# A change to a kernel

A Trainium2 kernel in Tile for eight cores. Each change is traced through the code before it is run; then its result is given, and at the end why.

## The inputs

From the reference program:

~~~python
D_MODEL = 1024
BATCH = 1
SEQ = 128
DEPTH = 2
DEC_BATCH = 1
DEC_SEQ = 512
PAST_LEN = 128
GRID_W = 64
N_MIXERS = 2
N_CONV_LAYERS = (DEPTH + 1) // 2
N_SSD_LAYERS = DEPTH // 2
CONV_WIDTH = 2 * D_MODEL
CONV_K = 31
SSD_INNER = 2 * D_MODEL
SSD_HEAD_DIM = 64
SSD_HEADS = SSD_INNER // SSD_HEAD_DIM
SSD_GROUPS = 4
D_STATE = 128
SSD_CONV_K = 5
CHUNK = 128
XBC_DIM = SSD_INNER + 2 * SSD_GROUPS * D_STATE
SSD_PROJ_DIM = SSD_INNER + XBC_DIM + 2 * SSD_HEADS
EPS = 1e-6
kernel_name = 'conv_ssd_hybrid_diffusion_step'
_drawn_inputs = setup_float32
def setup_float32(seed: int = 0) -> dict:
    key = jax.random.key(0)
    ks = jax.random.split(key, 32)
    f32 = jnp.float32
    nc, ns = N_CONV_LAYERS, N_SSD_LAYERS
    def nrm(k, shape, s):
        return jax.random.normal(k, shape, f32) * s
    def dt_bias(k):
        dt = jnp.exp(jax.random.uniform(k, (ns, SSD_HEADS), f32, math.log(1e-3), math.log(1e-1)))
        return dt + jnp.log(-jnp.expm1(-dt))
    state_shape = (DEC_BATCH, ns, SSD_HEADS, SSD_HEAD_DIM, D_STATE)
    return {
        'x_prompt': nrm(ks[0], (BATCH, SEQ, D_MODEL), 1.0),
        'x_sample': nrm(ks[1], (DEC_BATCH, DEC_SEQ, D_MODEL), 1.0),
        'state_fwd': nrm(ks[2], state_shape, 0.5),
        'state_bwd': nrm(ks[3], state_shape, 0.5),
        'c': nrm(ks[4], (DEC_BATCH, D_MODEL), 1.0),
        'c_ctx': nrm(ks[5], (D_MODEL,), 1.0),
        'ada_w': nrm(ks[6], (DEPTH, D_MODEL, 3 * D_MODEL), 0.5 * D_MODEL ** -0.5),
        'ada_b': nrm(ks[7], (DEPTH, 3 * D_MODEL), 0.02),
        'norm_g': 1.0 + nrm(ks[8], (DEPTH, D_MODEL), 0.1),
        'conv_w_in': nrm(ks[9], (nc, D_MODEL, 3 * CONV_WIDTH), D_MODEL ** -0.5),
        'conv_b_in': nrm(ks[10], (nc, 3 * CONV_WIDTH), 0.02),
        'conv_w_dw': nrm(ks[11], (nc, CONV_K, CONV_WIDTH), CONV_K ** -0.5),
        'conv_b_dw': nrm(ks[12], (nc, CONV_WIDTH), 0.02),
        'conv_ln_g': 1.0 + nrm(ks[13], (nc, CONV_WIDTH), 0.1),
        'conv_ln_b': nrm(ks[14], (nc, CONV_WIDTH), 0.02),
        'conv_w_out': nrm(ks[15], (nc, CONV_WIDTH, D_MODEL), CONV_WIDTH ** -0.5),
        'ssd_w_in': nrm(ks[16], (ns, D_MODEL, SSD_PROJ_DIM), D_MODEL ** -0.5),
        'ssd_w_conv': nrm(ks[17], (ns, SSD_CONV_K, XBC_DIM), SSD_CONV_K ** -0.5),
        'ssd_b_conv': nrm(ks[18], (ns, XBC_DIM), 0.02),
        'ssd_dt_bias_f': dt_bias(ks[19]),
        'ssd_dt_bias_b': dt_bias(ks[20]),
        'ssd_a_log_f': jnp.log(jax.random.uniform(ks[21], (ns, SSD_HEADS), f32, 1.0, 16.0)),
        'ssd_a_log_b': jnp.log(jax.random.uniform(ks[22], (ns, SSD_HEADS), f32, 1.0, 16.0)),
        'ssd_d': 1.0 + nrm(ks[23], (ns, SSD_HEADS), 0.1),
        'ssd_norm_g': 1.0 + nrm(ks[24], (ns, SSD_INNER), 0.1),
        'ssd_w_out': nrm(ks[25], (ns, SSD_INNER, D_MODEL), SSD_INNER ** -0.5),
        'final_norm_g': 1.0 + nrm(ks[26], (D_MODEL,), 0.1),
    }
def setup_float32(seed=0):
    import zlib
    import numpy as np
    out = dict(_drawn_inputs(seed))
    spreads = {}
    factors = {'conv_b_in': 8.0, 'conv_b_dw': 6.715, 'conv_ln_b': 8.0, 'ssd_d': 5.682}
    for name, (base, spread) in spreads.items():
        noise = np.random.default_rng([zlib.crc32(name.encode()), seed]).standard_normal(out[name].shape)
        drawn = base * np.exp(spread * noise) if base else spread * noise
        out[name] = jnp.asarray(drawn.astype(out[name].dtype))
    for name, factor in factors.items():
        out[name] = (out[name] * factor).astype(out[name].dtype)
    return out
def setup_inputs():
    return {k: jnp.asarray(v).astype(jnp.bfloat16) for k, v in setup_float32(0).items()}
~~~

## The kernel

This version passes the check below.

~~~python
import concourse.bass as bass
import concourse.tile as tile
from concourse import mybir
from concourse.masks import make_identity
BF = mybir.dt.bfloat16
F32 = mybir.dt.float32
A = mybir.ActivationFunctionType
O = mybir.AluOpType
RG = [list(range(8))]
EPS = 1e-6
ALL = ("core_a", "core_b", "hbm")
NEG = -30000.0
def input_shard_spec():
    return {"ada_w": (None, None, ALL), "ada_b": (None, ALL)}
def kernel(tc, ins, outs):
    with tc.sbuf_pool(name="sb", bufs=1) as sb, \
         tc.sbuf_pool(name="wk", bufs=2) as wk, \
         tc.psum_pool(name="ps", bufs=1) as pp:
        with tc.manual_schedule():
            _body(tc, ins, outs, sb, wk, pp)
def _body(tc, ins, outs, sb, wk, pp):
    nc = tc.nc
    V, S, G, T = nc.vector, nc.scalar, nc.gpsimd, nc.tensor
    pid = nc.partition_id()
    grp = pid // 2
    ld = nc.sync.dma_start
    def t_(name, shape, dt=BF, tag=None):
        return sb.tile(shape, dt, name=name, tag=tag or name)
    def bg(dt=F32):
        return pp.tile([128, 512], F32, name="bg", tag="bg", bufs=4)
    def sm():
        return pp.tile([128, 512], F32, name="sm", tag="sm", bufs=2)
    def tp(dt=BF):
        return pp.tile([128, 1024 if dt == BF else 512], dt, name="tpb" if dt == BF else "tpf", tag="tp", bufs=2)
    def gate(dma, *prev):
        for p in prev:
            tc.add_manual_dep(dma.ins, p.ins.name,
                              mybir.DependencyInfo(mybir.DependencyClass.Sync, mybir.DependencyReason.DATA), reason="order")
        return dma
    def pk(ap):
        return ap.rearrange("(k p) n -> p k n", p=128)
    def bc(ap, shape):
        return ap.unsqueeze(2).to_broadcast(shape)
    def flat(ap):
        return ap.rearrange("p a b -> p (a b)")
    cond = t_("cond", [128, 2, 8])
    ld(out=cond[:, 0, :], in_=ins["c_ctx"].rearrange("(p k) -> p k", k=8))
    ld(out=cond[:, 1, :], in_=ins["c"][0].rearrange("(p k) -> p k", k=8))
    aw = t_("aw", [128, 2, 8, 384], tag="W")
    ld(out=aw[:, 0], in_=ins["ada_w"][0].rearrange("(p k) n -> p k n", k=8))
    adab = t_("adab", [1, 2, 384])
    S.dma_start(out=adab[:], in_=ins["ada_b"][:].unsqueeze(0))
    vr = t_("vr", [56, 128])
    vr0 = t_("vr0", [16, 128])
    S.dma_start(out=vr0[:], in_=ins["norm_g"].rearrange("l (k p) -> (l k) p", p=128))
    xs_ = t_("xs_", [128, 4, 1024], tag="D")
    xp_ = t_("xp_", [128, 1024])
    for i in range(4):
        ld(out=xs_[:, i], in_=ins["x_sample"][0, 128 * i:128 * i + 128])
    ld(out=xp_[:], in_=ins["x_prompt"][0])
    wm = t_("wm", [128, 512])
    V.memset(wm[:], 0.0)
    epst = t_("epst", [128, 1], F32)
    V.memset(epst[:], EPS)
    mhalf = t_("mhalf", [128, 1], F32)
    V.memset(mhalf[:], -0.5)
    idb = t_("idb", [128, 128])
    make_identity(nc, idb[:])
    ones = t_("ones", [128, 128])
    V.memset(ones[:], 1.0)
    onescale = {}
    for n in (512, 1024, 2048):
        onescale[n] = t_(f"on{n}", [128, 128])
        V.memset(onescale[n][:], 1.0 / n)
    S.preload_act_table(A.Sigmoid)
    def warm(n):
        w = tp(F32)
        for _ in range(n):
            T.matmul(w[:], lhsT=wm[:, 0:128], rhs=wm[:], start=True, stop=True)
    warm(10)
    sc_ = t_("sc_", [128, 8, 2])
    sg_ = t_("sg_", [128, 2, 8])
    S.activation(out=sg_[:], in_=cond[:], func=A.Sigmoid)
    V.tensor_tensor(out=sc_[:].rearrange("p k c -> p c k"), in0=cond[:], in1=sg_[:], op=O.mult)
    vpad = [t_(f"vpad{t}", [128, 920]) for t in range(2)]
    stk = [t_(f"stk{t}", [128, 4, 916]) for t in range(2)]
    for t in range(2):
        G.memset(vpad[t][:], 0.0)
    x31 = t_("x31", [32, 256])
    G.memset(x31[:], 0.0)
    onesf = t_("onesf", [128, 128], F32)
    G.memset(onesf[:], 1.0)
    triF = t_("triF", [128, 128], F32)
    triB = t_("triB", [128, 128], F32)
    G.affine_select(out=triF[:], in_=onesf[:], compare_op=O.is_ge, fill=0.0, base=0,
                    pattern=[[1, 128]], channel_multiplier=-1)
    G.affine_select(out=triB[:], in_=onesf[:], compare_op=O.is_ge, fill=0.0, base=0,
                    pattern=[[-1, 128]], channel_multiplier=1)
    selS = t_("selS", [80, 192], F32)
    G.memset(selS[:], 0.0)
    G.affine_select(out=selS[:], in_=selS[:], compare_op=O.not_equal, fill=1.0, base=48,
                    pattern=[[-1, 192]], channel_multiplier=1)
    G.memset(selS[0:16], 0.0)
    selP = t_("selP", [16, 8, 16], F32)
    G.tensor_copy(out=selP[:], in_=idb[0:16, 0:16][:, None, :].to_broadcast([16, 8, 16]))
    m16 = t_("m16", [128, 8], F32)
    G.affine_select(out=m16[:], in_=onesf[:, 0:8], compare_op=O.is_ge, fill=0.0, base=0,
                    pattern=[[-16, 8]], channel_multiplier=1)
    G.affine_select(out=m16[:], in_=m16[:], compare_op=O.is_ge, fill=0.0, base=15,
                    pattern=[[16, 8]], channel_multiplier=-1)
    negm = t_("negm", [128, 4, 128])
    V.tensor_scalar(out=negm[:], in0=triF[:, None, :].to_broadcast([128, 4, 128]),
                    scalar1=-NEG, scalar2=NEG, op0=O.mult, op1=O.add)
    capB = t_("capB", [128, 128])
    V.tensor_scalar(out=capB[:], in0=triB[:], scalar1=1e30, scalar2=NEG, op0=O.mult, op1=O.add)
    oh = t_("oh", [128, 5, 4])
    ohf = oh[:].rearrange("p c h -> p (c h)")
    V.tensor_tensor(out=ohf, in0=idb[:, 0:20], in1=idb[:, 20:40], op=O.add)
    for b in (40, 64, 84, 104):
        V.tensor_tensor(out=ohf, in0=ohf, in1=idb[:, b:b + 20], op=O.add)
    ohh = t_("ohh", [128, 4])
    V.tensor_tensor(out=ohh[:], in0=oh[:, 0], in1=oh[:, 1], op=O.add)
    for c in range(2, 5):
        V.tensor_tensor(out=ohh[:], in0=ohh[:], in1=oh[:, c], op=O.add)
    mskc = t_("mskc", [128, 5], F32)
    V.tensor_tensor(out=mskc[:], in0=oh[:, :, 0], in1=oh[:, :, 1], op=O.add)
    V.tensor_tensor(out=mskc[:], in0=mskc[:], in1=oh[:, :, 2], op=O.add)
    V.tensor_tensor(out=mskc[:], in0=mskc[:], in1=oh[:, :, 3], op=O.add)
    mgr = [t_(f"mgr{l}", [128, 8, 6], F32) for l in range(2)]
    ml = [t_(f"ml{l}", [128, 6], F32) for l in range(2)]
    mg = [t_(f"mg{l}", [128, 2, 24], F32) for l in range(2)]
    za = t_("za", [128, 8, 160])
    va_ = t_("va_", [128, 8, 160])
    def ada(l):
        mp = sm()
        for i in range(3):
            o = mp[:, 2 * i:2 * i + 2]
            for k in range(8):
                T.matmul(o, lhsT=aw[:, l, k, 128 * i:128 * i + 128], rhs=sc_[:, k, :], start=k == 0, stop=False)
            T.matmul(o, lhsT=adab[0:1, l, 128 * i:128 * i + 128], rhs=ones[0:1, 0:2], start=False, stop=True)
        return V.tensor_copy(out=ml[l][:].rearrange("p (c i) -> p c i", c=2), in_=mp[:, 0:6].rearrange("p (i c) -> p c i", c=2))
    gm = t_("gm", [128, 2, 2, 8], F32)
    ngT = t_("ngT", [128, 72], F32)
    def modulation(l):
        V.tensor_copy(out=mg[l][:].rearrange("p c (r i) -> p c r i", r=8),
                      in_=mgr[l][:].rearrange("p r (c i) -> p c r i", c=2))
        for c in range(2):
            V.scalar_tensor_tensor(out=gm[:, l, c], in0=mg[l][:, c, 8:16], scalar=1.0,
                                   in1=ngT[:, 8 * l:8 * l + 8], op0=O.add, op1=O.mult)
    cc1 = tc.collective(replica_groups=RG, shared_outs=[mgr[0][:], mgr[1][:], za[:], va_[:]], sems=4)
    cc = cc1.__enter__()
    m0d = ada(0)
    inc = cc.remote_dma_broadcast_einops(mgr[0][:], ml[0][:], remote_sem=cc.sems[0], repeat="R p f -> S p R f")
    cc.wait_inc(cc.sems[0], inc, acquire=[mgr[0][:]])
    win = t_("win", [128, 3, 8, 256], tag="A")
    def ldwin(j):
        return ld(out=win[:, j], in_=pk(ins["conv_w_in"][0, :, bass.ds(pid * 256 + j * 2048, 256)]))
    own = bass.ds(pid * 256, 256)
    v7 = t_("v7", [7, 256])
    gate(ldwin(1), m0d)
    ld(out=v7[0:3], in_=ins["conv_b_in"][0].rearrange("(j c) -> j c", j=3)[:, own])
    ldwin(0)
    ld(out=x31[0:31], in_=ins["conv_w_dw"][0, :, own])
    ld(out=v7[3:4], in_=ins["conv_b_dw"][:, own])
    ld(out=v7[4:5], in_=ins["ssd_b_conv"][:, own])
    ld(out=v7[5:6, 0:128], in_=ins["ssd_b_conv"][:, bass.ds(grp * 128 + 2048, 128)])
    ld(out=v7[5:6, 128:256], in_=ins["ssd_b_conv"][:, bass.ds(grp * 128 + 2560, 128)])
    ld(out=v7[6:7].rearrange("o (a b) -> o a b", a=4),
       in_=ins["ssd_d"][:, bass.ds(pid * 4, 4)].unsqueeze(2).to_broadcast([1, 4, 64]))
    ldwin(2)
    ld(out=aw[:, 1], in_=ins["ada_w"][1].rearrange("(p k) n -> p k n", k=8))
    xo = t_("xo", [80, 1024], tag="xoy")
    ld(out=xo[0:16], in_=ins["x_prompt"][0, bass.ds(pid * 16, 16), :])
    ld(out=xo[16:80], in_=ins["x_sample"][0, bass.ds(pid * 64, 64), :])
    ld(out=vr[8:24], in_=ins["conv_ln_g"][0].rearrange("(k p) -> k p", p=128))
    ld(out=vr[24:40], in_=ins["conv_ln_b"][0].rearrange("(k p) -> k p", p=128))
    ld(out=vr[40:56], in_=ins["ssd_norm_g"][0].rearrange("(k p) -> k p", p=128))
    ld(out=vr[0:8], in_=ins["final_norm_g"].rearrange("(k p) -> k p", p=128))
    rows = t_("rows", [1, 2, 64])
    ld(out=rows[:, 0, 0:32], in_=ins["ssd_dt_bias_f"][:])
    ld(out=rows[:, 0, 32:64], in_=ins["ssd_dt_bias_b"][:])
    ld(out=rows[:, 1, 0:32], in_=ins["ssd_a_log_f"][:])
    ld(out=rows[:, 1, 32:64], in_=ins["ssd_a_log_b"][:])
    x5 = t_("x5", [5, 512])
    ld(out=x5[:, 0:256], in_=ins["ssd_w_conv"][0, :, own])
    ld(out=x5[:, 256:384], in_=ins["ssd_w_conv"][0, :, bass.ds(grp * 128 + 2048, 128)])
    ld(out=x5[:, 384:512], in_=ins["ssd_w_conv"][0, :, bass.ds(grp * 128 + 2560, 128)])
    h0 = t_("h0", [128, 2, 2, 128])
    for d, nm in enumerate(("state_fwd", "state_bwd")):
        lh = ld(out=h0[:, d], in_=ins[nm][0, 0, bass.ds(pid * 4, 4)].rearrange("(t h) p n -> (h p) t n", t=2))
    ss = t_("ss", [128, 5, 2], F32)
    rs = t_("rs", [128, 5], F32)
    junk = t_("junk", [128, 1024], tag="E")
    dgx = t_("dgx", [128, 5, 128])
    xt = [xs_[:, c] for c in range(4)] + [xp_[:]]
    tpx = tp()
    T.transpose(tpx[:, 0:16], vr0[:], idb[0:16, 0:16])
    V.tensor_copy(out=ngT[:, 0:16], in_=tpx[:, 0:16])
    for i in range(5):
        S.activation(out=junk[:, 0:512], in_=xt[i][:, 0:512], func=A.Square, accum_out=ss[:, i, 0:1])
        V.scalar_tensor_tensor(out=junk[:, 512:1024], in0=xt[i][:, 512:1024], scalar=1.0, in1=xt[i][:, 512:1024],
                               op0=O.mult, op1=O.mult, accum_out=ss[:, i, 1:2])
        if i in (2, 4):
            b = slice(0, 3) if i == 2 else slice(3, 5)
            V.scalar_tensor_tensor(out=ss[:, b, 0], in0=ss[:, b, 0], scalar=1024.0 * EPS, in1=ss[:, b, 1],
                                   op0=O.add, op1=O.add)
            G.tensor_tensor(out=rs[:, b], in0=ss[:, b, 0], in1=mhalf[:].to_broadcast([128, b.stop - b.start]), op=O.pow)
    for i in range(5):
        if i == 3:
            modulation(0)
        V.tensor_scalar(out=dgx[:, i], in0=idb[:], scalar1=rs[:, i:i + 1], scalar2=32.0, op0=O.mult, op1=O.mult)
    km = t_("km", [128, 4, 128])
    G.tensor_copy(out=km[:], in_=bc(ohh[:], [128, 4, 128]))
    rhs = [t_(f"rhs{d}", [128, 4, 128]) for d in range(2)]
    lhs = t_("lhs", [128, 2, 5, 128])
    for d in range(2):
        G.tensor_copy(out=rhs[d][64:128], in_=km[64:128])
        for c in range(5):
            G.tensor_copy(out=lhs[0:64, d, c], in_=mskc[0:64, c:c + 1].to_broadcast([64, 128]))
    hT = t_("hT", [128, 8, 640], tag="H")
    warm(9)
    gap = tp(F32)
    def xtr(k, pq):
        ps = bg()
        for i in range(4):
            T.matmul(ps[:, 128 * i:128 * i + 128], lhsT=xt[i][:, 128 * k:128 * k + 128], rhs=dgx[:, i], start=True, stop=True)
        T.matmul(pq, lhsT=xt[4][:, 128 * k:128 * k + 128], rhs=dgx[:, 4], start=True, stop=True)
        V.tensor_scalar(out=hT[:, k, 0:128], in0=pq, scalar1=gm[:, 0, 0, k:k + 1],
                        scalar2=mg[0][:, 0, k:k + 1], op0=O.mult, op1=O.add)
        if k % 2 == 0 or k == 7:
            S.activation(out=hT[:, k, 128:640], in_=ps[:], func=A.Identity,
                         scale=gm[:, 0, 1, k:k + 1], bias=mg[0][:, 1, k:k + 1])
        else:
            V.tensor_scalar(out=hT[:, k, 128:640], in0=ps[:], scalar1=gm[:, 0, 1, k:k + 1],
                            scalar2=mg[0][:, 1, k:k + 1], op0=O.mult, op1=O.add)
    def pmm(ps, pq, first, k, lw):
        T.matmul(ps[:], lhsT=lw, rhs=hT[:, k, 128:640], start=k == 0, stop=k == 7)
        T.matmul(pq, lhsT=lw, rhs=hT[:, k, 0:128], start=first, stop=k == 7, skip_group_check=True)
    def wl(j, t, k):
        return win[:, j, k, 128 * t:128 * t + 128]
    pqs = [sm(), sm()]
    g0 = a0 = None
    for k in range(8):
        xtr(k, pqs[k // 4][:, 128 * (k % 4):128 * (k % 4) + 128])
        if k == 2:
            g0, a0 = bg(), bg()
        if k >= 2:
            pmm(g0, gap[:, 0:128], k == 2, k - 2, wl(1, 0, k - 2))
            pmm(a0, gap[:, 128:256], False, k - 2, wl(0, 0, k - 2))
    for k in (6, 7):
        pmm(g0, gap[:, 0:128], False, k, wl(1, 0, k))
        pmm(a0, gap[:, 128:256], False, k, wl(0, 0, k))
    v7q = t_("v7q", [7, 256])
    G.tensor_copy(out=v7q[:].rearrange("r (t j c) -> r t j c", t=2, j=4), in_=v7[:].rearrange("r (t c j) -> r t j c", t=2, j=4))
    v7p = tp()
    for t in range(2):
        T.transpose(v7p[:, 8 * t:8 * t + 7], v7[:, 128 * t:128 * t + 128], idb[0:7, 0:7])
        T.transpose(v7p[:, 16 + 8 * t:16 + 8 * t + 7], v7q[:, 128 * t:128 * t + 128], idb[0:7, 0:7])
    vec = t_("vec", [128, 2, 8], F32)
    V.tensor_copy(out=vec[:, :, 0:7], in_=v7p[:, 0:16].rearrange("p (t j) -> p t j", t=2)[:, :, 0:7])
    V.tensor_copy(out=vec[:, :, 2:4], in_=v7p[:, 16:32].rearrange("p (t j) -> p t j", t=2)[:, :, 2:4])
    stI = t_("stI", [128, 32])
    G.tensor_tensor(out=stI[:], in0=idb[:, 0:32], in1=idb[:, 32:64], op=O.add)
    G.tensor_tensor(out=stI[:], in0=stI[:], in1=idb[:, 64:96], op=O.add)
    G.tensor_tensor(out=stI[:], in0=stI[:], in1=idb[:, 96:128], op=O.add)
    wcp = sm()
    for j in range(8):
        for s in range(4):
            T.matmul(wcp[32 * s:32 * s + 32, 8 * j:8 * j + 8], lhsT=x31[:, 128 * (j // 4) + j % 4:128 * (j // 4) + 128:4],
                     rhs=idb[0:32, s:32:4], start=True, stop=True, tile_position=(0, 32 * s))
    wcol = t_("wcol", [128, 64])
    V.tensor_copy(out=wcol[:], in_=wcp[:, 0:64])
    def srow(ap):
        return ap[:, 0:752].rearrange("p (r x) -> p r x", x=94)[:, :, 15:79]
    def r64(ap):
        return ap.rearrange("p (r x) -> p r x", x=64)
    lastst = {}
    def glu(t, gs, gp, as_, ap_):
        sg = wk.tile([128, 640], BF, name="sg", tag="sg")
        S.activation(out=sg[:, 128:640], in_=gs[:], func=A.Sigmoid, bias=vec[:, t, 1:2])
        S.activation(out=sg[:, 0:128], in_=gp, func=A.Sigmoid, bias=vec[:, t, 1:2])
        V.scalar_tensor_tensor(out=srow(vpad[t]), in0=r64(as_[:]), scalar=vec[:, t, 0:1],
                               in1=r64(sg[:, 128:640]), op0=O.add, op1=O.mult)
        V.scalar_tensor_tensor(out=vpad[t][:, 767:895], in0=ap_, scalar=vec[:, t, 0:1],
                               in1=sg[:, 0:128], op0=O.add, op1=O.mult)
    def stack(t):
        for s in range(4):
            lastst[t] = ld(out=stk[t][32 * s:32 * s + 32, :, :],
                           in_=vpad[t][:, s:s + 916])
    glu(0, g0, gap[:, 0:128], a0, gap[:, 128:256])
    stack(0)
    wp = []
    pieces = []
    wo0 = t_("wo0", [128, 16, 1024], tag="wo")
    def ldwo(dst, src, i, n=2, conv=False):
        blk = src[128 * n * i:128 * n * (i + 1)]
        if not conv:
            return ld(out=dst[:, n * i:n * i + n], in_=blk.rearrange("(k p) n -> p k n", p=128))
        for j in range(4):
            d = ld(out=dst[32 * j:32 * j + 32, n * i:n * i + n],
                   in_=blk.rearrange("(k c j) n -> j c k n", c=32, j=4)[j])
            pieces.append(d)
        return d
    def wo0piece(i, *prev):
        n0 = len(pieces)
        ldwo(wo0, ins["conv_w_out"][0], i, n=4, conv=True)
        for d in pieces[n0:]:
            gate(d, *prev)
        wp.append(d)
    wo0piece(0)
    w0 = t_("w0", [128, 64, 32])
    for h in range(2):
        V.tensor_tensor(out=w0[:, 32 * h:32 * h + 32], in0=bc(wcol[:, 32 * h:32 * h + 32], [128, 32, 32]),
                        in1=stI[:, None, :].to_broadcast([128, 32, 32]), op=O.mult)
    dg = t_("dg", [128, 4, 5, 128])
    wps = tp()
    for t in range(4):
        T.transpose(wps[:, 6 * t:6 * t + 5], x5[:, 128 * t:128 * t + 128], idb[0:5, 0:5])
    wc5 = t_("wc5", [128, 24], F32)
    for t in range(4):
        V.tensor_copy(out=wc5[:, 6 * t:6 * t + 5], in_=wps[:, 6 * t:6 * t + 5])
    def mkdg(t):
        for j in range(5):
            V.tensor_scalar(out=dg[:, t, j], in0=idb[:], scalar1=wc5[:, 6 * t + j:6 * t + j + 1], scalar2=None, op0=O.mult)
    mkdg(2)
    wzp = t_("wzp", [128, 8, 256], tag="E")
    G.tensor_copy(out=wzp[:].rearrange("p k (t j c) -> p k t j c", t=2, j=4),
                  in_=win[:, 2].rearrange("p k (t c j) -> p k t j c", t=2, j=4))
    g1, a1, pq, pa = bg(), bg(), sm(), sm()
    for k in range(8):
        pmm(g1, pq[:, 0:128], k == 0, k, wl(1, 1, k))
    for k in range(8):
        pmm(a1, pa[:, 0:128], k == 0, k, wl(0, 1, k))
    glu(1, g1, pq[:, 0:128], a1, pa[:, 0:128])
    stack(1)
    m1d = ada(1)
    for t in (3, 0, 1):
        mkdg(t)
    dgD = t_("dgD", [128, 2, 128])
    for t in range(2):
        V.tensor_scalar(out=dgD[:, t], in0=idb[:], scalar1=vec[:, t, 6:7], scalar2=None, op0=O.mult)
    inc = cc.remote_dma_broadcast_einops(mgr[1][:], ml[1][:], remote_sem=cc.sems[1], repeat="R p f -> S p R f")
    cc.wait_inc(cc.sems[1], inc, acquire=[mgr[1][:]])
    def to_tok(dst, t, prompt):
        return dst[:, :, 80 * t:80 * t + 16] if prompt else dst[:, :, 80 * t + 16:80 * t + 80]
    def r8(ap):
        return ap.rearrange("p (r x) -> p r x", r=8)
    zs0 = t_("zs0", [128, 8, 160], tag="z")
    for t in range(2):
        zz = bg()
        zp = sm()[:, 0:128]
        for k in range(8):
            pmm(zz, zp, k == 0, k, wzp[:, k, 128 * t:128 * t + 128])
        for src, n, pr in ((zz[:], 512, False), (zp, 128, True)):
            sg = wk.tile([128, 512], BF, name="sz", tag="sg")
            S.activation(out=sg[:, 0:n], in_=src, func=A.Sigmoid, bias=vec[:, t, 2:3])
            zl = V.scalar_tensor_tensor(out=to_tok(zs0, t, pr), in0=r8(src), scalar=vec[:, t, 2:3],
                                        in1=r8(sg[:, 0:n]), op0=O.add, op1=O.mult)
    S.preload_act_table_set("natural_log_exp_and_others")
    inc = cc.remote_dma_broadcast_einops(za[:], zs0[:], remote_sem=cc.sems[2], rearrange="R p S f -> S p R f")
    cc.wait_inc(cc.sems[2], inc, acquire=[za[:]])
    for i in range(1, 3):
        wo0piece(i)
    vrq = t_("vrq", [40, 128])
    G.tensor_copy(out=vrq[:].rearrange("r (j c) -> r j c", j=4), in_=vr[0:40].rearrange("r (c j) -> r j c", j=4))
    sp = t_("sp", [128, 2, 128])
    G.memset(sp[:], 0.0)
    def mids():
        modulation(1)
        tpv = tp()
        T.transpose(tpv[:, 0:56], vr[:], idb[0:56, 0:56])
        T.transpose(tpv[:, 56:96], vrq[:], idb[0:40, 0:40])
        V.tensor_copy(out=ngT[:, 16:72], in_=tpv[:, 0:56])
        V.tensor_copy(out=ngT[:, 24:56], in_=tpv[:, 64:96])
        xop = tp()
        for k in range(8):
            T.transpose(xop[:, 80 * k:80 * k + 80], xo[:, 128 * k:128 * k + 128], idb[0:80, 0:80])
        xoT = t_("xoT", [128, 640], F32, tag="xo")
        S.activation(out=xoT[:], in_=xop[:, 0:640], func=A.Copy)
        return xoT
    vc = t_("vc", [128, 8, 160])
    for t in range(2):
        if t == 1:
            xoT = mids()
        cs, cp = bg(), sm()
        for g in range(8):
            for j in range(4):
                lw = w0[:, (4 * t + j) * 8 + g, :]
                T.matmul(cs[32 * j:32 * j + 32, :], lhsT=lw,
                         rhs=stk[t][:, j, 4 * g:4 * g + 752].rearrange("p (r x) -> p r x", x=94)[:, :, 0:64],
                         start=g == 0, stop=g == 7, tile_position=(0, 32 * j))
            for j in range(4):
                lw = w0[:, (4 * t + j) * 8 + g, :]
                T.matmul(cp[32 * j:32 * j + 32, 0:128], lhsT=lw, rhs=stk[t][:, j, 752 + 4 * g:752 + 4 * g + 128],
                         start=g == 0, stop=g == 7, tile_position=(0, 32 * j), skip_group_check=True)
        b = vec[:, t, 3:4]
        S.activation(out=to_tok(vc, t, False)[:, 0:4], in_=r8(cs[:])[:, 0:4], func=A.Identity, bias=b)
        V.tensor_scalar(out=to_tok(vc, t, False)[:, 4:8], in0=r8(cs[:])[:, 4:8], scalar1=b, scalar2=None, op0=O.add)
        V.tensor_scalar(out=to_tok(vc, t, True), in0=r8(cp[:, 0:128]), scalar1=b, scalar2=None, op0=O.add)
    inc = cc.remote_dma_broadcast_einops(va_[:], vc[:], remote_sem=cc.sems[3], rearrange="R p S f -> S p R f")
    cc.wait_inc(cc.sems[3], inc, acquire=[va_[:]])
    cc1.__exit__(None, None, None)
    va = va_[:].rearrange("p r (t x) -> p (r t) x", t=2)
    zav = za[:].rearrange("p r (t x) -> p (r t) x", t=2)
    warm(4)
    hps = tp()
    for d in range(2):
        for t in range(2):
            T.transpose(hps[:, 256 * d + 128 * t:256 * d + 128 * t + 128], h0[:, d, t], idb[:])
    prev = t_("prev", [128, 2, 4, 256], tag="w0")
    V.tensor_copy(out=prev[:, 0, 0], in_=hps[:, 0:256])
    V.tensor_copy(out=prev[:, 1, 3], in_=hps[:, 256:512])
    def expand(name, src, n, dt=BF, tag=None, eng=G):
        e = t_(name, [128, n, 80], dt, tag=tag)
        if len(src) == 2:
            eng.tensor_copy(out=e[:, :, 0:16], in_=bc(src[0], [128, n, 16]))
            eng.tensor_copy(out=e[:, :, 16:80], in_=bc(src[1], [128, n, 64]))
        else:
            eng.tensor_copy(out=e[:], in_=bc(src[0], [128, n, 80]))
        return e
    lngx = expand("lngx", [ngT[:, 24:40]], 16, tag="lg")
    lnbx = expand("lnbx", [ngT[:, 40:56]], 16, tag="lb")
    gt0 = expand("gt0", [mg[0][:, 0, 16:24], mg[0][:, 1, 16:24]], 8, F32, tag="gx")
    g1x = expand("g1x", [gm[:, 1, 0], gm[:, 1, 1]], 8)
    s1x = expand("s1x", [mg[1][:, 0, 0:8], mg[1][:, 1, 0:8]], 8)
    H0, H1 = slice(0, 8), slice(8, 16)
    vsq = t_("vsq", [128, 16, 80], tag="vs")
    vsd = V.tensor_tensor(out=vsq[:, H0], in0=va[:, H0], in1=va[:, H0], op=O.mult)
    S.activation(out=vsq[:, H1], in_=va[:, H1], func=A.Square)
    wo0piece(3, vsd)
    swin = ins["ssd_w_in"][0]
    w1 = t_("w1", [128, 6, 8, 128], tag="W")
    ld(out=w1[:, 0], in_=pk(swin[:, bass.ds(grp * 128 + 4096, 128)]))
    ld(out=w1[:, 1], in_=pk(swin[:, bass.ds(grp * 128 + 4608, 128)]))
    wxs = w1[:, 2:4].rearrange("p i k n -> p (i k n)").rearrange("p (k n) -> p k n", k=8)
    ld(out=wxs, in_=pk(swin[:, bass.ds(pid * 256 + 2048, 256)]))
    wdt = t_("wdt", [128, 8, 64])
    ld(out=wdt[:], in_=pk(swin[:, 5120:5184]))
    st = bg()
    om = onescale[2048]
    for ct in range(16):
        T.matmul(st[:, 0:80], lhsT=om[:], rhs=va[:, ct], start=ct == 0, stop=ct == 15, skip_group_check=True)
    for ct in range(16):
        T.matmul(st[:, 80:160], lhsT=om[:], rhs=vsq[:, ct], start=False, stop=ct == 15, skip_group_check=True)
    mub = t_("mub", [128, 80])
    musq = t_("musq", [128, 80], F32)
    var = t_("var", [128, 80], F32)
    lnv = t_("lnv", [128, 80], F32)
    rlb = t_("rlb", [128, 80])
    V.tensor_copy(out=mub[:], in_=st[:, 0:80])
    S.activation(out=musq[:], in_=st[:, 0:80], func=A.Square)
    pt = t_("pt", [128, 16, 80], tag="pt")
    def mid(ap, n=8):
        return ap[:, None, :].to_broadcast([128, n, 80])
    V.tensor_tensor(out=pt[:, H0], in0=va[:, H0], in1=mid(mub), op=O.subtract)
    V.tensor_tensor(out=var[:], in0=st[:, 80:160], in1=musq[:], op=O.subtract)
    V.tensor_scalar(out=var[:], in0=var[:], scalar1=0.0, scalar2=None, op0=O.max)
    S.activation(out=lnv[:], in_=var[:], func=A.Ln, bias=epst[:])
    S.activation(out=rlb[:], in_=lnv[:], func=A.Exp, scale=-0.5)
    S.preload_act_table(A.Silu)
    ps_ = t_("ps_", [128, 16, 80])
    Q0, Q1 = slice(0, 4), slice(4, 8)
    def vtt(o, a, b, op):
        V.tensor_tensor(out=o, in0=a, in1=b, op=op)
    vtt(pt[:, H0], pt[:, H0], lngx[:, H0], O.mult)
    for q in (Q0, Q1):
        vtt(pt[:, q], pt[:, q], mid(rlb, 4), O.mult)
        vtt(pt[:, q], pt[:, q], lnbx[:, q], O.add)
        S.activation(out=ps_[:, q], in_=pt[:, q], func=A.Silu)
    vtt(pt[:, H1], va[:, H1], mid(mub), O.subtract)
    vtt(ps_[:, Q0], ps_[:, Q0], zav[:, Q0], O.mult)
    vtt(pt[:, H1], pt[:, H1], lngx[:, H1], O.mult)
    vtt(ps_[:, Q1], ps_[:, Q1], zav[:, Q1], O.mult)
    vtt(pt[:, H1], pt[:, H1], mid(rlb), O.mult)
    vtt(pt[:, H1], pt[:, H1], lnbx[:, H1], O.add)
    S.activation(out=ps_[:, H1], in_=pt[:, H1], func=A.Silu)
    vtt(ps_[:, H1], ps_[:, H1], zav[:, H1], O.mult)
    S.preload_act_table_set("natural_log_exp_and_others")
    def outproj(w, p):
        o = [bg() for _ in range(4)]
        def mm(ct, m):
            T.matmul(o[m // 2][:, 80 * (m % 2):80 * (m % 2) + 80], lhsT=w[:, ct, 128 * m:128 * m + 128],
                     rhs=p[:, ct, :], start=ct == 0 and m % 2 == 0, stop=ct == 15, skip_group_check=True)
        for ct in range(8):
            for m in range(8):
                mm(ct, m)
        for m in range(8):
            for ct in range(8, 16):
                mm(ct, m)
        return o
    warm(8)
    o0 = outproj(wo0, ps_)
    y1 = t_("y1", [128, 640], F32)
    ysq = t_("ysq", [128, 640])
    def residual(dst, o, gt, res):
        og = t_("og", [128, 640], F32, tag="pt")
        for q in range(4):
            c = slice(160 * q, 160 * q + 160)
            V.tensor_tensor(out=og[:, c], in0=o[q][:, 0:160], in1=flat(gt[:])[:, c], op=O.mult)
            V.tensor_tensor(out=dst[:, c], in0=og[:, c], in1=res[:, c], op=O.add)
            S.activation(out=ysq[:, c], in_=dst[:, c], func=A.Square)
    residual(y1, o0, gt0, xoT)
    y1g = t_("y1g", [128, 640], tag="yf")
    for hh in range(2):
        c = slice(320 * hh, 320 * hh + 320)
        G.tensor_tensor(out=y1g[:, c], in0=y1[:, c], in1=flat(g1x[:])[:, c], op=O.mult)
    st = sm()
    for k in range(8):
        T.matmul(st[:, 0:80], lhsT=onescale[1024][:], rhs=ysq[:, 80 * k:80 * k + 80], start=k == 0, stop=k == 7)
    r1b = t_("r1b", [128, 80])
    S.activation(out=lnv[:], in_=st[:, 0:80], func=A.Ln, bias=epst[:])
    S.activation(out=r1b[:], in_=lnv[:], func=A.Exp, scale=-0.5)
    h1 = [t_(f"h1{i}", [128, 320]) for i in range(2)]
    hg = t_("hg", [128, 2, 8, 320], tag="A")
    dtx = t_("dtx", [80, 8, 24], F32)
    with tc.collective(replica_groups=RG, shared_outs=[hg[:], dtx[:]], sems=3) as cc:
        for hh in range(2):
            c = slice(320 * hh, 320 * hh + 320)
            v4 = h1[hh][:].rearrange("p (k x) -> p k x", k=4)
            V.tensor_tensor(out=v4, in0=y1g[:, c].rearrange("p (k x) -> p k x", k=4), in1=mid(r1b, 4), op=O.mult)
            V.tensor_tensor(out=h1[hh][:], in0=h1[hh][:], in1=flat(s1x[:])[:, c], op=O.add)
            inc = cc.remote_dma_broadcast_einops(hg[:, hh], h1[hh][:], remote_sem=cc.sems[hh], repeat="R p f -> S p R f")
            cc.wait_inc(cc.sems[hh], inc, acquire=[hg[:, hh]])
        def dsh(ap):
            return ap.rearrange("p (d s h) -> p s d h", d=2, s=8)
        dps = tp(F32)
        T.matmul(dps[0:80, 64:128], lhsT=ones[0:1, 0:80], rhs=dsh(rows[:, 1]), start=True, stop=False, skip_group_check=True)
        T.matmul(dps[0:80, 0:64], lhsT=ones[0:1, 0:80], rhs=dsh(rows[:, 0]), start=False, stop=False, skip_group_check=True)
        for k in range(8):
            T.matmul(dps[0:80, 0:64], lhsT=h1[k // 4][:, 80 * (k % 4):80 * (k % 4) + 80], rhs=dsh(wdt[:, k]),
                     start=False, stop=k == 7, skip_group_check=True)
        an = t_("an", [80, 64], F32)
        S.activation(out=an[:], in_=dps[0:80, 64:128], func=A.Exp)
        dtr = t_("dtr", [80, 64], F32)
        dmn = t_("dmn", [80, 64], F32)
        pack = t_("pack", [80, 8, 24], F32)
        pv = pack[:].rearrange("p s (i q) -> p i s q", i=3)
        def sq(ap):
            return ap.rearrange("p (s q) -> p s q", s=8)
        V.tensor_copy(out=dtr[:], in_=dps[0:80, 0:64])
        V.scalar_tensor_tensor(out=dmn[:], in0=dtr[:], scalar=-1.0, in1=dtr[:], op0=O.mult, op1=O.min)
        S.activation(out=dmn[:], in_=dmn[:], func=A.Exp)
        S.activation(out=dmn[:], in_=dmn[:], func=A.Ln, bias=1.0)
        V.scalar_tensor_tensor(out=pv[:, 0], in0=sq(dtr[:]), scalar=0.0, in1=sq(dmn[:]), op0=O.max, op1=O.add)
        V.scalar_tensor_tensor(out=pv[:, 1], in0=pv[:, 0], scalar=-1.0, in1=sq(an[:]), op0=O.mult, op1=O.mult)
        V.tensor_scalar(out=sq(dmn[:]), in0=pv[:, 0], scalar1=1e-18, scalar2=None, op0=O.max)
        S.activation(out=pv[:, 2], in_=sq(dmn[:]), func=A.Ln)
        inc = cc.remote_dma_broadcast_einops(dtx[:], pack[:], remote_sem=cc.sems[2], rearrange="R p S f -> S p R f")
        cc.wait_inc(cc.sems[2], inc, acquire=[dtx[:]])
    hv = hg[:].rearrange("p w r (k x) -> p w r k x", k=4)
    xpd = t_("xpd", [128, 4, 648], tag="H")
    G.memset(xpd[:], 0.0)
    gt1 = expand("gt1", [mg[1][:, 0, 16:24], mg[1][:, 1, 16:24]], 8, F32)
    ngx = expand("ngx", [ngT[:, 56:72]], 16, tag="lg")
    warm(8)
    def w1k(i, k):
        if i < 2:
            return w1[:, i, k, :]
        if i < 4:
            return wxs[:, k, 128 * (i - 2):128 * (i - 2) + 128]
        return wz[:, k, 128 * (i - 4):128 * (i - 4) + 128]
    def pj(ps, pq, first, i, k):
        T.matmul(ps[:], lhsT=w1k(i, k), rhs=hv[:, k // 4, :, k % 4, 16:80], start=k == 0, stop=k == 7)
        T.matmul(pq, lhsT=w1k(i, k), rhs=hv[:, k // 4, :, k % 4, 0:16], start=first, stop=k == 7, skip_group_check=True)
    us = [bg() for _ in range(4)]
    up = sm()
    def half(hh, tiles):
        for i in tiles:
            for k in range(4 * hh, 4 * hh + 4):
                pj(us[i], up[:, 128 * i:128 * i + 128], i == 0 and k == 0, i, k)
    half(0, (0, 1))
    dsp = tp(F32)
    dsel = dtx[:].rearrange("p (c w) f -> p c w f", w=2)
    T.matmul(dsp[:, 96:288], lhsT=flat(selP[:]), rhs=flat(dtx[0:16]), start=True, stop=True, skip_group_check=True)
    for w in range(2):
        T.matmul(dsp[:, 0:96].rearrange("p (c f) -> p c f", c=4), lhsT=selS[:, 64 - 64 * w:192 - 64 * w], rhs=dsel[:, :, w],
                 start=False, stop=w == 1, skip_group_check=True)
    dl = t_("dl", [128, 5, 3, 8], F32)
    dlp = t_("dlp", [128, 8, 24], F32)
    V.tensor_tensor(out=dlp[:], in0=dsp[:, 96:288].rearrange("p (r f) -> p r f", r=8), in1=bc(m16[:], [128, 8, 24]), op=O.mult)
    V.tensor_reduce(out=dl[:, 0].rearrange("p i q -> p (i q)"), in_=dlp[:].rearrange("p r f -> p f r"),
                    axis=mybir.AxisListType.X, op=O.add)
    gl = V.tensor_copy(out=dl[:, 1:5], in_=dsp[:, 0:96].rearrange("p (c i q) -> p c i q", c=4, i=3))
    wz = w1[:, 4:6].rearrange("p i k n -> p (i k n)").rearrange("p (k n) -> p k n", k=8)
    lz = ld(out=wz, in_=pk(swin[:, bass.ds(pid * 256, 256)]))
    gate(lz, gl)
    fgr = t_("fgr", [80, 1024], tag="xp_")
    ld(out=fgr[:], in_=ins["final_norm_g"][:].unsqueeze(0).to_broadcast([80, 1024]))
    wo1 = t_("wo1", [128, 16, 1024], tag="wo")
    def wo1piece(i):
        d = ldwo(wo1, ins["ssd_w_out"][0], i)
        if i >= 2:
            gate(d, wp[-2])
        wp.append(d)
    wo1piece(0)
    half(0, (2, 3))
    acp = sm()
    la = dl[:, :, 1]
    T.matmul(acp[:, 0:40], lhsT=triF[:], rhs=la, start=True, stop=True)
    T.matmul(acp[:, 40:80], lhsT=triB[:], rhs=la, start=True, stop=True)
    T.matmul(acp[:, 80:120], lhsT=onesf[:], rhs=la, start=True, stop=True)
    half(1, (0, 1))
    ac = t_("ac", [128, 2, 5, 4], F32)
    acq = acp[:, 0:80].rearrange("p (w c d h) -> p w c d h", w=2, c=5, d=2)
    for d in range(2):
        V.tensor_copy(out=ac[:, d], in_=acq[:, d, :, d, :])
    nac = t_("nac", [128, 2, 5, 4], F32)
    V.tensor_tensor(out=nac[:], in0=dl[:, :, 2].rearrange("p c (d h) -> p d c h", d=2), in1=ac[:], op=O.subtract)
    eac = t_("eac", [128, 2, 20])
    S.activation(out=eac[:], in_=ac[:].rearrange("p d c h -> p d (c h)"), func=A.Exp)
    for src, b in ((ac, 0), (nac, 64)):
        res = wk.tile([128, 2, 20], F32, name="res", tag="res")
        sv = src[:].rearrange("p d c h -> p d (c h)")
        V.tensor_copy(out=sp[:, :, b:b + 20], in_=sv)
        V.tensor_tensor(out=res[:], in0=sv, in1=sp[:, :, b:b + 20], op=O.subtract)
        V.tensor_copy(out=sp[:, :, b + 20:b + 40], in_=res[:])
        V.tensor_tensor(out=res[:], in0=res[:], in1=sp[:, :, b + 20:b + 40], op=O.subtract)
        V.tensor_copy(out=sp[:, :, b + 40:b + 60], in_=res[:])
    spp = tp()
    for d in range(2):
        T.transpose(spp[:, 128 * d:128 * d + 128], sp[:, d], idb[:])
    for d in range(2):
        T.transpose(spp[0:20, 256 + 128 * d:384 + 128 * d], eac[:, d], idb[:])
    half(1, (2, 3))
    acT = t_("acT", [64, 4, 128])
    V.tensor_copy(out=acT[:, 0:2], in_=spp[0:64, 0:256].rearrange("p (d x) -> p d x", d=2))
    def lrow(c):
        V.tensor_tensor(out=lhs[64:128, :, c], in0=spp[64:128, 0:256].rearrange("p (d x) -> p d x", d=2),
                        in1=mskc[64:128, c:c + 1].unsqueeze(2).to_broadcast([64, 2, 128]), op=O.mult)
    lrow(0)
    for d in range(2):
        V.tensor_tensor(out=rhs[d][0:64], in0=acT[:, d][:, None, :].to_broadcast([64, 4, 128]), in1=km[0:64], op=O.mult)
    for c in range(1, 5):
        lrow(c)
    xcol = {0: 2, 1: 3, 2: 0, 3: 1}
    for i in range(4):
        S.activation(out=xpd[:, xcol[i], 134:646], in_=us[i][:], func=A.Copy)
    for i in range(4):
        V.tensor_copy(out=xpd[:, xcol[i], 2:130], in_=up[:, 128 * i:128 * i + 128])
    V.tensor_copy(out=acT[0:20, 2:4], in_=spp[0:20, 256:512].rearrange("p (d x) -> p d x", d=2))
    ead = tc.dram_tile([2, 20, 128], BF, name="ead")
    ld(out=ead[:].rearrange("d k l -> k d l"), in_=acT[0:20, 2:4])
    CE = t_("CE", [128, 2, 4, 4, 128], tag="D")
    for d in range(2):
        ld(out=CE[:, d].rearrange("p c h l -> p (c h l)"),
           in_=ead[d, 4:20].rearrange("k l -> (k l)").unsqueeze(0).to_broadcast([128, 2048]))
    for i in range(1, 8):
        wo1piece(i)
    tot = t_("tot", [128, 2, 5, 4], F32)
    V.tensor_copy(out=tot[:].rearrange("p d c h -> p c d h"), in_=acp[:, 80:120].rearrange("p (c d h) -> p c d h", c=5, d=2))
    cd = t_("cd", [128, 2, 5, 4], F32)
    wst = t_("wst", [128, 2, 5, 4], F32)
    V.tensor_tensor(out=wst[:], in0=tot[:], in1=ac[:], op=O.subtract)
    E_ = t_("E_", [128, 5, 512], tag="E")
    xT = t_("xT", [128, 4, 640], tag="stk0")
    ebs = {}
    def seg(c, d):
        sgp = bg()
        T.matmul(sgp[:], lhsT=lhs[:, d, c], rhs=rhs[d][:], start=True, stop=d == 1)
        if d == 0:
            T.matmul(sgp[:], lhsT=idb[:], rhs=negm[:], start=False, stop=True)
            e = E_[:, c]
        else:
            s4 = sgp[:].rearrange("p (h l) -> p h l", h=4)
            V.tensor_tensor(out=s4, in0=s4, in1=capB[:, None, :].to_broadcast([128, 4, 128]), op=O.min)
            e = ebs[c] = wk.tile([128, 512], BF, name="eb", tag="eb")[:]
        S.activation(out=e, in_=sgp[:], func=A.Exp)
    def eadd(c):
        V.tensor_tensor(out=E_[:, c], in0=E_[:, c], in1=ebs[c], op=O.add)
    cpq = sm()
    CO = (2, 3, 0, 1)
    def convp():
        for i, t in enumerate(CO):
            for j in range(5):
                T.matmul(cpq[:, 128 * i:128 * i + 128], lhsT=dg[:, t, j], rhs=xpd[:, t, j:j + 128],
                         start=i == 0 and j == 0, stop=j == 4, skip_group_check=True)
    def convs(t):
        cs = bg()
        for j in range(5):
            T.matmul(cs[:], lhsT=dg[:, t, j], rhs=xpd[:, t, 132 + j:132 + j + 512], start=j == 0, stop=j == 4)
        return cs
    def silu(i, cs):
        t = CO[i]
        b = vec[:, t, 4:5] if t < 2 else vec[:, t - 2, 5:6]
        S.activation(out=xT[:, t, 128:640], in_=cs[:], func=A.Silu, bias=b)
        S.activation(out=xT[:, t, 0:128], in_=cpq[:, 128 * i:128 * i + 128], func=A.Silu, bias=b)
    seg(0, 0)
    seg(0, 1)
    seg(1, 0)
    for c in range(1, 5):
        seg(c, 1)
        eadd(c - 1)
        if c == 1:
            convp()
        if c < 4:
            seg(c + 1, 0)
    eadd(4)
    S.activation(out=cd[:], in_=tot[:], func=A.Exp)
    S.activation(out=wst[:], in_=wst[:], func=A.Exp)
    V.tensor_tensor(out=wst[:], in0=wst[:], in1=dl[:, :, 0].rearrange("p c (d h) -> p d c h", d=2), op=O.mult)
    S.preload_act_table(A.Silu)
    xk = t_("xk", [128, 5, 384])
    xw = t_("xw", [128, 5, 2, 256], tag="lb")
    Mt = t_("Mt", [128, 5, 4, 128], tag="mt")
    def ts(c):
        return slice(128 * c, 128 * c + 128)
    def prep(c):
        tq = tp()
        for t in range(3):
            T.transpose(tq[:, 128 * t:128 * t + 128], xT[:, t, ts(c)], idb[:])
        V.tensor_copy(out=xk[:, c], in_=tq[:, 0:384])
        for d in range(2):
            (V if d == 0 else G).tensor_tensor(
                out=xw[:, c, d].rearrange("p (h x) -> p h x", h=4),
                in0=xk[:, c, 0:256].rearrange("p (h x) -> p h x", h=4),
                in1=bc(wst[:, d, c], [128, 4, 64]), op=O.mult)
    def cbm(c):
        cbp = tp(F32)
        T.matmul(cbp[:, 0:128], lhsT=xT[:, 2, ts(c)], rhs=xT[:, 3, ts(c)], start=True, stop=True)
        cb = wk.tile([128, 128], BF, name="cb", tag="cb")
        S.activation(out=cb[:], in_=cbp[:, 0:128], func=A.Copy)
        V.tensor_tensor(out=Mt[:, c], in0=E_[:, c].rearrange("p (h l) -> p h l", h=4),
                        in1=cb[:, None, :].to_broadcast([128, 4, 128]), op=O.mult)
    def cem(c):
        for d in range(2):
            V.tensor_tensor(out=CE[:, d, c - 1], in0=CE[:, d, c - 1],
                            in1=xT[:, 3, ts(c)][:, None, :].to_broadcast([128, 4, 128]), op=O.mult)
    def state(d, step):
        c = 1 + step if d == 0 else 4 - step
        nx = c if d == 0 else c - 2
        sp_ = bg()
        T.matmul(sp_[:, 0:256], lhsT=xk[:, c, 256:384], rhs=xw[:, c, d], start=True, stop=True)
        tmp = wk.tile([128, 256], F32, name="stmp", tag="eb")
        G.tensor_tensor(out=tmp[:].rearrange("p (h x) -> p h x", h=4),
                        in0=prev[:, d, c - 1].rearrange("p (h x) -> p h x", h=4),
                        in1=bc(cd[:, d, c], [128, 4, 64]), op=O.mult)
        V.tensor_tensor(out=prev[:, d, nx], in0=tmp[:], in1=sp_[:, 0:256], op=O.add)
    zs1 = t_("zs1", [128, 2, 640], tag="pt")
    zz, zq = {}, {}
    def zproj(t, ks):
        if 0 in ks:
            zz[t], zq[t] = bg(), sm()
        for k in ks:
            pj(zz[t], zq[t][:, 0:128], k == 0, 4 + t, k)
    def zsilu(t):
        S.activation(out=zs1[:, t, 128:640], in_=zz[t][:], func=A.Silu)
        S.activation(out=zs1[:, t, 0:128], in_=zq[t][:, 0:128], func=A.Silu)
    for i in range(4):
        silu(i, convs(CO[i]))
        if i == 2:
            for c in (0, 1, 4):
                cbm(c)
            cem(1)
            cem(4)
    zproj(0, range(0, 4))
    prep(1)
    prep(4)
    zproj(0, range(4, 8))
    state(0, 0)
    state(1, 0)
    prep(2)
    prep(3)
    zsilu(0)
    cbm(2)
    zproj(1, range(0, 4))
    state(0, 1)
    state(1, 1)
    prep(0)
    cbm(3)
    cem(2)
    zproj(1, range(4, 8))
    zsilu(1)
    state(0, 2)
    state(1, 2)
    cem(3)
    fs = t_("fs", [128, 2, 2, 128])
    fsp = bg()
    for d in range(2):
        for t in range(2):
            T.matmul(fsp[:, 256 * d + 128 * t:256 * d + 128 * t + 128], lhsT=xw[:, 0, d, 128 * t:128 * t + 128],
                     rhs=xk[:, 0, 256:384], start=True, stop=True)
    S.activation(out=fs[:], in_=fsp[:].rearrange("p (d t n) -> p d t n", d=2, t=2), func=A.Copy)
    S.preload_act_table_set("natural_log_exp_and_others")
    yz = t_("yz", [128, 8, 160], tag="z")
    def yout(c):
        yp = bg()
        for t in range(2):
            o = yp[:, 128 * t:128 * t + 128]
            T.matmul(o, lhsT=dgD[:, t], rhs=xT[:, t, ts(c)], start=t == 0, stop=False, skip_group_check=True)
            mm = []
            for hh in range(2):
                h = 2 * t + hh
                mm.append((hh, xk[:, c, 64 * h:64 * h + 64], Mt[:, c, h]))
            if c > 0:
                for d in range(2):
                    for hh in range(2):
                        h = 2 * t + hh
                        mm.append((hh, prev[:, d, c - 1, 64 * h:64 * h + 64], CE[:, d, c - 1, h]))
            for i, (hh, l_, r_) in enumerate(mm):
                T.matmul(o[64 * hh:64 * hh + 64], lhsT=l_, rhs=r_, start=False, stop=i >= len(mm) - 2,
                         tile_position=(0, 64 * hh), skip_group_check=True)
        src = yp[:, 0:256].rearrange("p (t r x) -> p r t x", t=2, r=8 if c == 0 else 2)
        yv = yz[:].rearrange("p r (t x) -> p r t x", t=2)
        o = yv[:, :, :, 0:16] if c == 0 else yv[:, 2 * c - 2:2 * c, :, 16:80]
        V.tensor_tensor(out=o, in0=src, in1=zs1[:, :, ts(c)].rearrange("p t (r x) -> p r t x", r=8 if c == 0 else 2), op=O.mult)
    for c in (0, 1, 4, 2, 3):
        yout(c)
    ya_ = t_("ya_", [128, 8, 160], tag="za")
    fg = t_("fg", [128, 8, 512], tag="stk1")
    with tc.collective(replica_groups=RG, shared_outs=[fg[:], ya_[:]], sems=2) as cc:
        inc = cc.remote_dma_broadcast_einops(ya_[:], yz[:], remote_sem=cc.sems[0], rearrange="R p S f -> S p R f")
        cc.wait_inc(cc.sems[0], inc, acquire=[ya_[:]])
        inc = cc.remote_dma_broadcast_einops(fg[:], fs[:].rearrange("p a b c -> p (a b c)"), remote_sem=cc.sems[1],
                                             repeat="R p f -> S p R f")
        cc.wait_inc(cc.sems[1], inc, acquire=[fg[:]])
    for d in range(2):
        for t in range(2):
            ld(out=outs[2 + d][0, 0].rearrange("(r t h) p n -> t (h p) r n", r=8, t=2)[t],
               in_=fg[:, :, 256 * d + 128 * t:256 * d + 128 * t + 128])
    ya = ya_[:].rearrange("p r (t x) -> p (r t) x", t=2)
    warm(8)
    y2s = t_("y2s", [128, 16, 80], tag="va_")
    V.tensor_tensor(out=y2s[:, H0], in0=ya[:, H0], in1=ya[:, H0], op=O.mult)
    S.activation(out=y2s[:, H1], in_=ya[:, H1], func=A.Square)
    st = bg()
    for g in range(4):
        for q in range(4):
            T.matmul(st[:, 80 * g:80 * g + 80], lhsT=onescale[512][:], rhs=y2s[:, 4 * g + q],
                     start=g == 0 and q == 0, stop=q == 3, skip_group_check=True)
    yn = t_("yn", [128, 16, 80], tag="vc")
    V.tensor_tensor(out=yn[:, H0], in0=ya[:, H0], in1=ngx[:, H0], op=O.mult)
    V.tensor_tensor(out=yn[:, H1], in0=ya[:, H1], in1=ngx[:, H1], op=O.mult)
    lg = t_("lgv", [128, 320], F32, tag="musq320")
    rgb = t_("rgb", [128, 4, 80])
    p1 = t_("p1", [128, 16, 80], tag="vs")
    for h in range(2):
        c = slice(160 * h, 160 * h + 160)
        S.activation(out=lg[:, c], in_=st[:, c], func=A.Ln, bias=epst[:])
        S.activation(out=rgb[:, 2 * h:2 * h + 2].rearrange("p a b -> p (a b)"), in_=lg[:, c], func=A.Exp, scale=-0.5)
        for g in (2 * h, 2 * h + 1):
            V.tensor_tensor(out=p1[:, 4 * g:4 * g + 4], in0=yn[:, 4 * g:4 * g + 4], in1=mid(rgb[:, g], 4), op=O.mult)
    warm(3)
    o1 = outproj(wo1, p1)
    y2 = t_("y2", [128, 640], tag="yf")
    residual(y2, o1, gt1, y1)
    fp = sm()
    for k in range(8):
        T.matmul(fp[0:80, 0:1], lhsT=ysq[:, 80 * k:80 * k + 80], rhs=onescale[1024][:, 0:1], start=k == 0, stop=k == 7)
    ft = tp()
    for k in range(8):
        T.transpose(ft[0:80, 128 * k:128 * k + 128], y2[:, 80 * k:80 * k + 80], idb[:])
    fl = t_("fl", [80, 1], F32)
    rf = t_("rf", [80, 1], F32)
    S.activation(out=fl[:], in_=fp[0:80, 0:1], func=A.Ln, bias=epst[0:80])
    S.activation(out=rf[:], in_=fl[:], func=A.Exp, scale=-0.5)
    yo = t_("yo", [80, 1024], tag="xoy")
    yg = t_("yg", [80, 2, 8, 512], tag="A")
    with tc.collective(replica_groups=RG, shared_outs=[yg[:]], sems=2) as cc:
        for hh in range(2):
            c = slice(512 * hh, 512 * hh + 512)
            V.scalar_tensor_tensor(out=yo[:, c], in0=ft[0:80, c], scalar=rf[:, 0:1], in1=fgr[:, c], op0=O.mult, op1=O.mult)
            inc = cc.remote_dma_broadcast_einops(yg[:, hh], yo[:, c], remote_sem=cc.sems[hh], repeat="R p f -> S p R f")
            cc.wait_inc(cc.sems[hh], inc, acquire=[yg[:, hh]])
    for hh in range(2):
        c = slice(512 * hh, 512 * hh + 512)
        ld(out=outs[1][0, :, c].rearrange("(r i) d -> i r d", r=8), in_=yg[16:80, hh])
        S.dma_start(out=outs[0][0, :, c].rearrange("(r i) d -> i r d", r=8), in_=yg[0:16, hh])
~~~

## The check

Each version is built for the chip and then run in the instruction-level simulator with its race detector on. The run must end, and the outputs must be finite and agree with the reference within bounds. A version can fail by a data race, a semaphore race, a deadlock, NaN or inf, wrong values, a read of memory that it has not written, or a refusal by the build. The simulator fills memory that was never written with NaN and refuses most reads of bytes that still belong to an earlier tile. Tile gives a tile its slot at its first write; tiles of one tag take their slots in the order in which the code first writes them, while other ready work may be reordered; a deadlock over slots is found when the kernel is built.

## Change 1, to the kernel above

~~~diff
--- before.py
+++ after.py
@@ -2,6 +2,7 @@
 import concourse.tile as tile
 from concourse import mybir
 from concourse.masks import make_identity
+from concourse.libnrt import PhysicalAddress, get_dma_mask_from_physical, logical_to_physical_core_id
 BF = mybir.dt.bfloat16
 F32 = mybir.dt.float32
 A = mybir.ActivationFunctionType
@@ -18,6 +19,20 @@
          tc.psum_pool(name="ps", bufs=1) as pp:
         with tc.manual_schedule():
             _body(tc, ins, outs, sb, wk, pp)
+def to_rank0(tc, cc, sem, out, src, n):
+    for arm in tc.SwitchCoreId([mybir.EngineType.Pool], n=n):
+        rank = arm.logical % 8
+        base = arm.logical - rank
+        dst = logical_to_physical_core_id(base)
+        me = logical_to_physical_core_id(arm.logical)
+        pa = PhysicalAddress.from_phys(dst, node_id=arm.pa.node_id)
+        for i, (o, s) in enumerate(zip(out(rank), src)):
+            cc.remote_dma(o, s, remote_sem=sem[i], pid=pa.pnc, routing_id=pa.rid,
+                          dma_engine_mask=get_dma_mask_from_physical(me, dst))
+        if rank == 0:
+            inc = sum(get_dma_mask_from_physical(logical_to_physical_core_id(base + r), dst).bit_count() for r in range(8))
+            for i, a in enumerate(out(None)):
+                cc.wait_inc(sem[i], inc, acquire=[a])
 def _body(tc, ins, outs, sb, wk, pp):
     nc = tc.nc
     V, S, G, T = nc.vector, nc.scalar, nc.gpsimd, nc.tensor
@@ -859,8 +874,8 @@
         for hh in range(2):
             c = slice(512 * hh, 512 * hh + 512)
             V.scalar_tensor_tensor(out=yo[:, c], in0=ft[0:80, c], scalar=rf[:, 0:1], in1=fgr[:, c], op0=O.mult, op1=O.mult)
-            inc = cc.remote_dma_broadcast_einops(yg[:, hh], yo[:, c], remote_sem=cc.sems[hh], repeat="R p f -> S p R f")
-            cc.wait_inc(cc.sems[hh], inc, acquire=[yg[:, hh]])
+        to_rank0(tc, cc, cc.sems, lambda r: [yg[:, hh] if r is None else yg[:, hh, r] for hh in range(2)],
+                 [yo[:, 0:512], yo[:, 512:1024]], 128)
     for hh in range(2):
         c = slice(512 * hh, 512 * hh + 512)
         ld(out=outs[1][0, :, c].rearrange("(r i) d -> i r d", r=8), in_=yg[16:80, hh])
~~~

### Trace

1. The diff, hunk by hunk.
 - Hunk 1 imports `PhysicalAddress`, `get_dma_mask_from_physical` and `logical_to_physical_core_id`. No buffer is touched.
 - Hunk 2 adds `to_rank0`. It opens a Pool switch over core ids (`n=n`, 128 at the call), two `cc.remote_dma` per arm on `sem[0]` and `sem[1]`, and two `cc.wait_inc` only under `if rank == 0`.
 - Hunk 3 removes, from the last collective, two `remote_dma_broadcast_einops` and two `wait_inc` on `cc.sems[0..1]`. It calls `to_rank0` after the `hh` loop instead. Buffers: `yo` [80,1024] BF, tag "xoy"; `yg` [80,2,8,512] BF, tag "A". No PSUM bank is added; `ft` and `rf` are read as before.

2. Operand shapes. `out(rank)` is `[yg[:, hh, r] for hh in range(2)]`, and each element is [80,512]. The sources are `yo[:, 0:512]` and `yo[:, 512:1024]`, each [80,512]. Rank 0 sends to slot 0, rank 3 to slot 3, rank 7 to slot 7, all at base core 0. The slots are disjoint over rank and `hh`, so two senders never share bytes. `out(None)` gives `yg[:, hh]`, the union of the eight slots. The late binding in the lambda is harmless, because `hh` is the comprehension's own variable. Dtypes match (BF to BF), and both memories are SBUF, so the PSUM prohibition for DMA is not met.

3. Source readiness. `yo[:, c]` is written by `V.scalar_tensor_tensor` for `hh` 0 and then 1, before the `to_rank0` call in the code. Tile traces a read of `yo` by each remote DMA and makes the Pool side wait on the Vector write. Tile schedules the whole switch as one unit, after both halves' writes. It closes as to data.

4. Semaphore values. For logical core 0, `base` is 0 and `dst` is the physical core of 0. The wait is `sum(get_dma_mask_from_physical(phys(base + r), dst).bit_count() for r in range(8))`. Each sender r uses exactly the mask for (its `me`, `dst`), which is the same expression term by term. If an engine in a mask posts one increment, the total on `sem[0]` is that sum, and the same holds for `sem[1]`. The waited value is the full total from all eight senders, so a partial arrival cannot satisfy it. The two halves use different semaphores, so one half cannot fill the other's count. The helper's accounting for a mask is not printed; the printed expressions agree.

5. Could another arm's wait disturb the count? The arms whose `arm.logical` is 0, 8, 16 and so on up to 120 have `rank == 0`, so 16 pairs of `wait_inc` are traced, and a core runs only one arm. Whether `wait_inc` keeps a running target across arms is in a helper not printed. With eight cores, only arms 0 to 7 are run. Nothing printed shows a hang.

6. What do ranks 1 to 7 receive? The removed broadcast had `repeat="R p f -> S p R f"`: every core wrote its slice to all receivers, and every core waited. The new DMA has a single destination, `PhysicalAddress.from_phys(dst, ...)` with `dst` made from `base`. For arm 5, `rank` is 5, `base` is 0 and the write lands in core 0's `yg[:, hh, 5]`. No sender names core 5 as a destination. So no instruction on any core writes core 5's `yg`.

7. Is `yg` read on those cores? The lines after the collective are unchanged: `ld(out=outs[1][0, :, c]..., in_=yg[16:80, hh])` and `S.dma_start(out=outs[0][0, :, c]..., in_=yg[0:16, hh])`. They stand outside the switch and under no test of rank. Cores 1 to 7 issue all four of them. Each reads all eight slots of its own `yg`.

8. What do those bytes hold? Tag "A" with one buffer is used by `win`, then `hg`, then `yg`. Per partition, `win` is 3·8·256·2 = 12288 B, `hg` is 2·8·320·2 = 10240 B and `yg` is 2·8·512·2 = 16384 B. The slot is the maximum, 16384 B. On core 5, bytes 0 to 10239 were last written as `hg`, bytes 10240 to 12287 were last written as `win`, and bytes 12288 to 16383 were never written under this tag. `yg[:, 0]` spans bytes 0 to 8191, entirely old `hg`. `yg[:, 1]` spans 8192 to 16383 and crosses all three kinds.

9. Might `shared_outs=[yg[:]]` or the local trace of `remote_dma(o, ...)` count as the write? `shared_outs` gives Tile a slot and an order for dependencies. Neither moves bytes into core 5. The simulator's stated rule is about bytes still belonging to an earlier tile, and a declaration is not a store. If the declaration did transfer ownership, the bytes would still be old `hg` and `win` data and NaN bytes.

10. Ordering on cores 1 to 7. No new race is visible: with no writer of their `yg`, the output DMAs have nothing remote to race with. The earlier `hg` reads by `pj` precede the slot's reuse through Tile's release. On rank 0, `acquire=[a]` orders the stores behind the full counts, so its two outputs are right by the printed code.

11. Other places. The state collective on `fg` and `ya_` is untouched. `y2`, `ft` and `fgr` are unchanged. The growth in SBUF is nil.

12. Weighing. Rank 0's path closes through equal masks and sums. The fault is certain on every schedule for the other seven cores: their stores read `yg` without a writer, with the earlier `hg` in the first half and `win` or unwritten bytes in the second. The read of the earlier tile's bytes comes at the store itself, before any comparison of outputs, so a refused read is forecast ahead of NaN in an output. The remaining doubt is whether cores other than rank 0 are held to the same rule, and whether the declared shared output transfers ownership of the bytes.

Verdict before the run: it reads memory that it has not written, or goes out of bounds (chance of passing: 27 in 100).

### Result

The version read memory that it had not written, or went out of bounds.

~~~text
concourse.bass_interp.WorkerFailure: Worker process crashed during simulation: 2 (exit code 1), 3 (exit code 1), 4 (exit code 1), 5 (exit code 1), 6 (exit code 1), 7 (exit code 1), 8 (exit code 1)
Worker 2 raised RuntimeError: Attempt to read data for sbuf tensor yg_1882 (id: 167) accessed memory that's potentially conflicting with
- hg_1120 (line 43, id: 108)
(The other workers' errors are in this exception's `raised`, and on stderr.)
~~~

## Why change 1 failed

Another version passed the same check. Against the failing version (the hunks that bear on the fault; 2 others are left out):

~~~diff
--- before.py
+++ after.py
@@ -796,6 +796,8 @@
                      rhs=xk[:, 0, 256:384], start=True, stop=True)
     S.activation(out=fs[:], in_=fsp[:].rearrange("p (d t n) -> p d t n", d=2, t=2), func=A.Copy)
     S.preload_act_table_set("natural_log_exp_and_others")
+    yg = t_("yg", [80, 2, 8, 512], tag="A")
+    G.memset(yg[:].bitcast(F32), 0.0)
     yz = t_("yz", [128, 8, 160], tag="z")
     def yout(c):
         yp = bg()
@@ -869,7 +871,6 @@
     S.activation(out=fl[:], in_=fp[0:80, 0:1], func=A.Ln, bias=epst[0:80])
     S.activation(out=rf[:], in_=fl[:], func=A.Exp, scale=-0.5)
     yo = t_("yo", [80, 1024], tag="xoy")
-    yg = t_("yg", [80, 2, 8, 512], tag="A")
     with tc.collective(replica_groups=RG, shared_outs=[yg[:]], sems=2) as cc:
         for hh in range(2):
             c = slice(512 * hh, 512 * hh + 512)
~~~

`to_rank0` pushes every slice to one core: `dst = logical_to_physical_core_id(base)`. The removed broadcast with `repeat="R p f -> S p R f"` filled `yg` on all eight. After the change nothing writes `yg` on ranks 1 to 7, yet `ld(out=outs[1]...in_=yg[16:80, hh])` and the `S.dma_start` from `yg[0:16, hh]` run on every core.

`yg` shares tag "A" with `hg`. Per partition `hg` is 10240 B and `yg` 16384 B, so `yg[:, 0]` (bytes 0 to 8191) is wholly old `hg`. The join pads the semaphore total for the other arms, so these loads are not held up; they read bytes still owned by `hg`. The message names that pair on worker 2 and reports workers 2 to 8 failing, seven of the eight, as the code gives for ranks 1 to 7. The deciding rule, that most reads of bytes which still belong to an earlier tile are refused, comes from the check above, and the message shows it for this read.

The repair's `G.memset(yg[:].bitcast(F32), 0.0)`, with `yg` moved earlier, writes all 16384 B of each of the tile's 80 partitions on every core. It silences the check: ranks 1 to 7 then store zeros, not the result. On a chip (not run) the failing version's rank 0 stores are right by the code and its other ranks would store stale bytes; no printed line says whether those outputs are used.

The trace in hindsight. The forecast was right, by the true cause; steps 6 to 8 decided it.

Step 6 is loose in "every core waited": `wait_inc` executes nothing by default; on each core only the later DMAs that read `yg`, and the end of the kernel, waited for the count. Step 12 is false in "`win` or unwritten bytes in the second": the second half, 8192 to 16383, also begins with `hg` bytes 8192 to 10239, as step 8 had it. The other numbers recount correctly: 12288, 10240, 16384, and 16 arms of rank 0.

The message settles step 9: neither `shared_outs` nor the remote destination counted as a write. The padding rule settles step 5's doubt over differing arms. Steps 4 and 5 rested on helpers not printed. The pass with zeros suggests the other ranks' values are not compared.

To carry over. When a broadcast to all cores becomes a send to one, check every unconditional read of the destination on the cores that no longer receive, and which earlier tile of that tag still owns the bytes.
